# A change to a kernel

A Trainium2 kernel in Tile for eight cores. Each change is traced through the code before it is run; then its result is given, and at the end why.

## The inputs

From the reference program:

~~~python
D_MODEL = 2048
BATCH = 1
SEQ = 512
DEPTH = 1
POOL_WINDOWS = (2, 4, 8, 16)
POOL_GROUPS = 4
POOL_GROUP_DIM = D_MODEL // 16
POOL_WIDTH = POOL_GROUPS * POOL_GROUP_DIM
GDN_HEAD_DIM = 128
GDN_HEADS = (3 * D_MODEL // 8) // GDN_HEAD_DIM
GDN_WIDTH = GDN_HEADS * GDN_HEAD_DIM
GDN_CONV = 4
GDN_CHUNK = 64
LRU_BLOCK_DIM = 128
LRU_WIDTH = D_MODEL - POOL_WIDTH - GDN_WIDTH
LRU_BLOCKS = LRU_WIDTH // LRU_BLOCK_DIM
LRU_CONV = 4
LRU_C = 8.0
IN_SIZES = (POOL_WIDTH, GDN_WIDTH, GDN_WIDTH, GDN_WIDTH, GDN_WIDTH, GDN_HEADS, GDN_HEADS, LRU_WIDTH, LRU_WIDTH)
IN_COLS = POOL_WIDTH + 4 * GDN_WIDTH + 2 * GDN_HEADS + 2 * LRU_WIDTH
D_FF = 3 * D_MODEL
FFN_CONV = 3
EPS = 1e-6
kernel_name = 'hymba_pool_gdn_rglru_convffn'
~~~

The reference program's inputs, by name, type and shape, before any split over the cores:

~~~text
x: bfloat16 [1, 512, 2048]
norm1_w: bfloat16 [1, 2048]
w_in: bfloat16 [1, 2048, 5132]
pool_w: bfloat16 [1, 4, 128, 128]
pool_b: bfloat16 [1, 4, 128]
pool_scale: bfloat16 [1, 512]
gdn_conv_w: bfloat16 [1, 4, 2304]
gdn_a_log: bfloat16 [1, 6]
gdn_dt_bias: bfloat16 [1, 6]
gdn_norm_w: bfloat16 [1, 128]
lru_conv_w: bfloat16 [1, 4, 768]
lru_conv_b: bfloat16 [1, 768]
lru_wa: bfloat16 [1, 6, 128, 128]
lru_ba: bfloat16 [1, 768]
lru_wx: bfloat16 [1, 6, 128, 128]
lru_bx: bfloat16 [1, 768]
lru_lambda: bfloat16 [1, 768]
w_out: bfloat16 [1, 2048, 2048]
norm2_w: bfloat16 [1, 2048]
ffn_up: bfloat16 [1, 2048, 12288]
ffn_conv_w: bfloat16 [1, 3, 6144]
ffn_down: bfloat16 [1, 6144, 2048]
final_norm_w: bfloat16 [2048]
~~~

## The kernel

This version passes the check below. Parts that the changes do not touch are left out, as marked.

~~~python
import numpy as np
import ml_dtypes
from concourse import mybir
import concourse.bass as bass
from concourse.mybir import AluOpType as A, ActivationFunctionType as F
BF = mybir.dt.bfloat16
F32 = mybir.dt.float32
GROUPS = [list(range(8))]
ALL8 = ("core_a", "core_b", "hbm")
LEVELS = (1, 2, 4, 8, 16, 32, 64)
EPS = 1e-6
def input_shard_spec():
    return {
        "x": (None, ALL8, None),
        "w_out": (None, None, ALL8),
        "ffn_down": (None, ALL8, None),
        "ffn_conv_w": (None, None, ALL8),
    }
def const_tables():
# ... lines 20 to 27 stand in the diff
    for b in LEVELS[:-1]:
        masks.append(((q // b) % 2 == 0) & (p // b == q // b + 1))
    cb2 = np.stack(masks, 1).astype(ml_dtypes.bfloat16)
    sel = np.zeros((128, 4, 64))
    for j in range(4):
        for k in range(128):
            sel[k, j, 16 * j + k % 16] = 1
    m16 = np.zeros((128, 64), np.float32)
    for a in range(64):
# ... lines 37 to 46 stand in the diff
            for s in range(max(0, t - w + 1), t + 1):
                band[g, s, 0, t] += 1.0 / min(t + 1, w)
                band[g, s, 1, t] += 1.0 / w
            for s in range(t - w + 1, 0):
# ... lines 51 to 57 stand in the diff
    out = outs[0][0]
    V, S, G, T = nc.vector, nc.scalar, nc.gpsimd, nc.tensor
    dma = nc.sync.dma_start
    tabs = {k: nc.inline_tensor(v, name="tab_" + k) for k, v in const_tables().items()}
    pid = nc.sync.partition_id()
    h6 = pid % 6
    p4 = pid % 4
    win = ins["w_in"][0].rearrange("(k p) f -> p k f", p=128)
    up = ins["ffn_up"][0].rearrange("(k p) f -> p k f", p=128)
    with (
        tc.sbuf_pool(name="keep", bufs=1) as keep,
        tc.psum_pool(name="ps", bufs=1) as pp,
        tc.manual_schedule(engines={mybir.EngineType.Activation, mybir.EngineType.SP}),
    ):
        cnt = [0]
        def bank(i, dtype=F32, shape=None):
            cnt[0] += 1
            if shape is None:
                shape = [128, 512] if dtype == F32 else [128, 1024]
            return pp.tile(shape, dtype, name="bk%d_%d" % (i, cnt[0]), tag="bank%d" % i)
        rot = [0]
        def mm(dtype=F32, shape=None):
# ... lines 80 to 91 stand in the diff
        PT = kt([128, 57], F32, "PT")
        y2_all = kt([128, 8, 2, 512], BF, "y2_all")
        yg_all = kt([128, 8, 512], BF, "yg_all")
        x1_all = [kt([128, 8, 512], BF, "x1_all%d" % m) for m in range(2)]
        ss_all = kt([8, 512], F32, "ss_all")
        xr64 = kt([64, 8, 256], BF, "xr64")
        xo = kt([64, 8, 256], BF, "xo")
# ... lines 99 to 112 stand in the diff
        wb = {n: et([128, 16, 128], BF, "w_" + n) for n in ("q", "k", "v", "xr")}
        cb2 = et([128, 14, 128], BF, "cb2")
        band = et([128, 3, 128], BF, "band")
# ... lines 116 to 133 stand in the diff
        dma(out=prm[27:39, :], in_=ins["gdn_conv_w"][0].rearrange("t (j h c) -> t j h c", j=3, c=128)[:, :, bass.ds(h6, 1), :].rearrange("t j a c -> (t j a) c"))
        dma(out=prm[23:27, :], in_=ins["lru_conv_w"][0][:, bass.ds(c0, 128)])
        for r, nm in ((17, "lru_conv_b"), (18, "lru_ba"), (19, "lru_bx"), (20, "lru_lambda")):
            dma(out=prm[r:r + 1, :], in_=ins[nm][0:1, bass.ds(c0, 128)])
        dma(out=prm[21:22, :], in_=ins["pool_b"][0][bass.ds(p4, 1), :])
        dma(out=prm[22:23, :], in_=ins["pool_scale"][0:1, bass.ds(128 * p4, 128)])
# ... lines 140 to 147 stand in the diff
        dma(out=wawx[:, 0, :], in_=ins["lru_wa"][0][bass.ds(h6, 1)].rearrange("a p c -> (a p) c"))
        dma(out=wawx[:, 1, :], in_=ins["lru_wx"][0][bass.ds(h6, 1)].rearrange("a p c -> (a p) c"))
        dma(out=band[:], in_=tabs["band"][bass.ds(p4, 1)].rearrange("a p b c -> (a p) b c"))
        dma(out=poolw[:], in_=ins["pool_w"][0][bass.ds(p4, 1)].rearrange("a p c -> (a p) c"))
        def load_up(gv, i, t):
            dma(out=t[:], in_=up[:, :, bass.ds(6144 * gv + 256 * i + 768 * pid, 256)])
# ... lines 154 to 164 stand in the diff
            sems=9)
        cc = cc_cm.__enter__()
        sems = iter(cc.sems)
        def bcast(dst, src, **kw):
            s = next(sems)
# ... lines 170 to 201 stand in the diff
        col = lambda i: PT[:, i:i + 1]
        dg = et([128, 16, 128], BF, "dg")
        for t in range(4):
            for j in range(3):
                V.tensor_scalar(dg[:, 4 * j + t, :], ident, col(27 + 3 * t + j), None, A.mult)
            V.tensor_scalar(dg[:, 12 + t, :], ident, col(23 + t), None, A.mult)
# ... lines 208 to 230 stand in the diff
        pg = bank(5)
        T.matmul(pg[:, 0:4], lhsT=tri, rhs=gcol(GG), start=True, stop=True)
        T.matmul(pg[:, 4:8], lhsT=onesf, rhs=gcol(GG), start=True, stop=True)
        V.tensor_copy(gs[:, GC:GC + 2, :], pg[:, 0:8].rearrange("p (a b) -> p a b", a=2))
        V.tensor_tensor(gcol(KDS), gcol(GL), gcol(GC), A.subtract)
        S.activation(gcol(EG), gcol(GC), F.Exp)
        S.activation(gcol(KDS), gcol(KDS), F.Exp)
        S.activation(gcol(EGL), gcol(GL), F.Exp)
        V.tensor_tensor(gcol(KBS), gcol(BE), gcol(EG), A.mult)
        V.tensor_scalar(gcol(VBS), gcol(BE), 0.5, None, A.mult)
        trg = et([128, 4, 128], F32, "trg")
        idb = et([128, 4, 128], F32, "idb")
        egI = et([128, 4, 128], BF, "egI")
        for n in range(4):
            V.tensor_scalar(trg[:, n, :], tri, gs[:, GG, n:n + 1], None, A.mult)
        for n in range(4):
            V.tensor_scalar(idb[:, n, :], identf, gs[:, BE, n:n + 1], None, A.mult)
            G.tensor_scalar(egI[:, n, :], ident, gs[:, EGL, n:n + 1], None, A.mult)
        pgr = bank(6)
        T.matmul(pgr[:], lhsT=onesf, rhs=trg[:].rearrange("p n t -> p (n t)"), start=True, stop=True)
        pbr = bank(7)
        T.matmul(pbr[:], lhsT=onesf, rhs=idb[:].rearrange("p n t -> p (n t)"), start=True, stop=True)
        dua = et([128, 4, 128], F32, "dua")
        dla = et([128, 4, 128], F32, "dla")
        for n in range(4):
            V.tensor_scalar(dua[:, n, :], pgr[:, 128 * n:128 * n + 128], gs[:, GC, n:n + 1], 0.0, A.subtract, A.min)
            V.tensor_scalar(dla[:, n, :], pgr[:, 128 * n:128 * n + 128], gs[:, GC, n:n + 1], 0.0, A.subtract, A.max)
        DU = et([128, 4, 128], BF, "DU")
        DL = et([128, 4, 128], BF, "DL")
        DUb = et([128, 4, 128], BF, "DUb")
        DLb = et([128, 4, 128], BF, "DLb")
        DUi = et([128, 4, 128], BF, "DUi")
        eGr = et([128, 512], BF, "eGr")
        S.activation(DU[:], dua[:], F.Exp)
        S.activation(DL[:], dla[:], F.Exp, scale=-1.0)
        S.activation(eGr[:], pgr[:], F.Exp)
        V.tensor_tensor(DUb[:], DU[:], pbr[:].rearrange("p (n t) -> p n t", n=4), A.mult)
# ... lines 268 to 281 stand in the diff
        V.tensor_tensor(lp[:, 1:2], lp[:, 0:1], col(20), A.max)
        S.activation(lp[:, 2:3], lp[:, 1:2], F.Exp, scale=-1.0)
        S.activation(lp[:, 3:4], lp[:, 2:3], F.Ln, bias=one1)
        V.scalar_tensor_tensor(lp[:, 4:5], lp[:, 0:1], 0.0, lp[:, 3:4], A.max, A.add)
        V.tensor_scalar(lp[:, 5:6], lp[:, 4:5], -4.0, None, A.mult)
        V.tensor_scalar(lp[:, 6:7], lp[:, 4:5], 4.0, None, A.mult)
        hb = et([128, 4], F32, "hb")
# ... lines 289 to 298 stand in the diff
            p = mm()
# ... lines 300 to 336 stand in the diff
            T.matmul(pkk[:, c], lhsT=kT[:, c], rhs=kT[:, c], start=True, stop=True)
# ... lines 338 to 353 stand in the diff
            T.transpose(pkt[:, c], kT[:, c], ident)
        ktok = et([128, 4, 128], BF, "ktok")
        S.activation(ktok[:], pkt[:, 0:512].rearrange("p (n t) -> p n t", n=4), F.Copy)
# ... lines 357 to 384 stand in the diff
            rowst = Rt[:].rearrange("p n (j two b) -> p n j two b", two=2, b=b)
            nj = 64 // b
            py = bank(4, F32)
            pyv = py[:, 0:256].rearrange("p (n j b) -> p n j b", n=4, b=b)
            for n in range(4):
                T.matmul(pyv[:, n], lhsT=LB[b][:, n, :], rhs=rows[:, n, :, 1, :], start=True, stop=True)
            y = et([128, 4, 64], BF, "y%d" % (LEVELS.index(b) % 2))
            S.activation(y[:].rearrange("p n f -> p (n f)"), py[:, 0:256], F.Copy)
            if not last:
                pz = bank(5, F32)
                pzv = pz[:, 0:256].rearrange("p (n j b) -> p n j b", n=4, b=b)
                for n in range(4):
                    T.matmul(pzv[:, n], lhsT=UB[b][:, n, :], rhs=rowst[:, n, :, 0, :], start=True, stop=True)
                z = et([128, 4, 64], BF, "z%d" % (LEVELS.index(b) % 2))
                V.tensor_copy(z[:].rearrange("p n f -> p (n f)"), pz[:, 0:256])
            p1 = bank(6, F32)
            for n in range(4):
                T.matmul(p1[:, 64 * n:64 * n + 64], lhsT=Rt[:, n, :], rhs=y[:, n, :], start=True, stop=True)
            if not last:
                p2 = bank(7, F32)
                for n in range(4):
                    T.matmul(p2[:, 64 * n:64 * n + 64], lhsT=R[:, n, :], rhs=z[:, n, :], start=True, stop=True)
            for n in range(0, 4, 4):
                V.tensor_tensor(rows[:, :, :, 1, :], rows[:, :, :, 1, :],
                                p1[:, 0:256].rearrange("p (n j b) -> p n j b", n=4, b=b), A.subtract)
                if not last:
# ... lines 411 to 421 stand in the diff
        T.matmul(pi[:], lhsT=wawx[:, 1, :], rhs=xc[:], start=True, stop=True)
        tr = et([128, 512], F32, "tr")
        ti = et([128, 512], BF, "ti")
# ... lines 425 to 486 stand in the diff
            T.matmul(pw[n // 2][:, 256 * (n % 2):256 * (n % 2) + 256], lhsT=R[:, n, :], rhs=kv[:, n, :], start=True, stop=True)
        S.activation(wcu[:, 0:2, :], pw[0][:].rearrange("p (n t) -> p n t", n=2), F.Copy)
        V.tensor_copy(wcu[:, 2:4, :], pw[1][:].rearrange("p (n t) -> p n t", n=2))
        wc = lambda n: wcu[:, n, 0:128]
        uc = lambda n: wcu[:, n, 128:256]
        pA = bank(6)
        AT = et([128, 2, 128], BF, "AT")
        for n in (1, 2):
            T.matmul(pA[:, 128 * n - 128:128 * n], lhsT=wc(n), rhs=kd[:, n, :], start=True, stop=True)
        V.tensor_tensor(AT[:], egI[:, 1:3, :], pA[:, 0:256].rearrange("p (n t) -> p n t", n=2), A.subtract)
        st_ps = bank(7)
        SS = et([128, 3, 128], BF, "SS")
        for n in range(3):
            c = slice(128 * n, 128 * n + 128)
# ... lines 501 to 504 left out
        pQ = bank(5)
        for n in range(1, 4):
            T.matmul(pQ[:, 128 * n - 128:128 * n], lhsT=wc(n), rhs=att[:, n, :], start=True, stop=True)
        Qe = et([128, 3, 128], BF, "Qe")
        V.tensor_tensor(Qe[:], qd[:, 128:512].rearrange("p (n t) -> p n t", n=3), pQ[:, 0:384].rearrange("p (n t) -> p n t", n=3), A.subtract)
        po = bank(4)
        for n in range(4):
            c = slice(128 * n, 128 * n + 128)
# ... lines 513 to 528 stand in the diff
        og = et([128, 512], BF, "og")
        V.tensor_tensor(og[:], po[:], gz[:], A.mult)
        pon = bank(6)
        T.matmul(pon[:], lhsT=ones, rhs=osq[:], start=True, stop=True)
        lno = et([128, 512], F32, "lno")
        ro = et([128, 512], BF, "ro")
        S.activation(lno[:], pon[:], F.Ln, scale=1.0 / 128, bias=eps1)
        S.activation(ro[:], lno[:], F.Exp, scale=-0.5)
        yg = et([128, 512], BF, "yg")
        V.tensor_tensor(yg[:], og[:], ro[:], A.mult)
        bcast(yg_all[:], yg[:], repeat="R p f -> S p R f")
        x1s = [et([128, 512], BF, "x1s%d" % m) for m in range(2)]
        x1q = et([128, 2, 512], BF, "x1q")
        order = [("l", j) for j in range(6)] + [("p", j) for j in range(4)]
        po1 = [mm(), mm()]
        for m in range(2):
            mc = slice(128 * m, 128 * m + 128)
            for i, (kind, j) in enumerate(order):
                kk = j if kind == "p" else 10 + j
                T.matmul(po1[m][:], lhsT=wout[:, kk, mc], rhs=y2_all[:, j, 1 if kind == "p" else 0, :], start=(i == 0), stop=False)
            for r in range(8):
                T.matmul(po1[m][:, 64 * r:64 * r + 64], lhsT=xo[:, r, mc], rhs=ident[0:64, 0:64], start=False, stop=False)
        n2col = et([128, 2], F32, "n2col")
        n2r = et([2, 128], BF, "n2r")
        dma(out=n2r[:], in_=ins["norm2_w"][0].rearrange("(k p) -> k p", p=128)[bass.ds(2 * pid, 2), :])
        pn2 = bank(7, BF)
        T.transpose(pn2[:, 0:2], n2r[:], ident[0:2, 0:2])
        V.tensor_copy(n2col[:], pn2[:, 0:2])
        for m in range(2):
            mc = slice(128 * m, 128 * m + 128)
            for j in range(6):
                T.matmul(po1[m][:], lhsT=wout[:, 4 + j, mc], rhs=yg_all[:, j, :], start=False, stop=(j == 5))
            S.activation(x1s[m][:], po1[m][:], F.Copy, scale=n2col[:, m:m + 1])
            bcast(x1_all[m][:], x1s[m][:], repeat="R p f -> S p R f")
            V.tensor_copy(x1T[:, m, :], po1[m][:])
            V.tensor_tensor(x1q[:, m, :], x1T[:, m, :], x1T[:, m, :], A.mult)
        pq = bank(6)
        for m in range(2):
            T.matmul(pq[0:1, :], lhsT=ones[:, 0:1], rhs=x1q[:, m, :], start=(m == 0), stop=(m == 1))
        ssr = et([1, 512], F32, "ssr")
        V.tensor_copy(ssr[:], pq[0:1, :])
        bcast(ss_all[:], ssr[:], repeat="R p f -> S (R p) f")
        cc_cm.__exit__(None, None, None)
        early_cm.__exit__(None, None, None)
        late_cm = tc.sbuf_pool(name="late", bufs=1, reuse_waits="tile")
        late = late_cm.__enter__()
        lt = lambda shape, dtype, name: late.tile(shape, dtype, name=name, tag=name)
        down = lt([128, 6, 2048], BF, "down")
        for gv in range(2):
            for i in (1, 2):
                upw[gv][i] = lt([128, 16, 256], BF, "upw%d_%d" % (gv, i))
        y2f = y2_all[:].rearrange("p r a f -> p (r a f)")
# ... lines 581 to 586 stand in the diff
        dma(out=down[:], in_=ins["ffn_down"][0].rearrange("(k p) f -> p k f", p=128))
        for j in range(4):
            dma(out=fnw[16 * j:16 * j + 16, :], in_=ins["final_norm_w"][512 * j:512 * j + 512].partition_broadcast(16))
        pr2 = bank(7)
        T.matmul(pr2[:], lhsT=onesf[0:8, :], rhs=ss_all[:], start=True, stop=True)
        lr2 = lt([128, 512], F32, "lr2")
        r2 = lt([128, 512], BF, "r2")
        S.activation(lr2[:], pr2[:], F.Ln, scale=1.0 / 2048, bias=eps1)
        S.activation(r2[:], lr2[:], F.Exp, scale=-0.5)
        x1r = lt([128, 4, 256], BF, "x1r")
        px = bank(5, BF)
        for i in range(4):
# ... lines 599 to 604 stand in the diff
            nb[0] = (nb[0] + 1) % 7
            return bank(nb[0])
        for f in range(6):
            pgv = []
            for gv in range(2):
                p = fbank()
                for m in range(2):
                    for r in range(8):
                        T.matmul(p[:], lhsT=upw[gv][f // 2][:, 2 * r + m, 128 * (f % 2):128 * (f % 2) + 128], rhs=x1_all[m][:, r, :],
# ... lines 614 to 618 left out
            w3 = lambda t: col(39 + 6 * t + f)
            cv = lt([128, 512], BF, "cv%d" % (f % 2))
            V.tensor_scalar(cv[:], gp[:, 2:514], w3(2), None, A.mult)
            V.scalar_tensor_tensor(cv[:], gp[:, 1:513], w3(1), cv[:], A.mult, A.add)
            V.scalar_tensor_tensor(cv[:], gp[:, 0:512], w3(0), cv[:], A.mult, A.add)
            gl = lt([128, 512], BF, "gl%d" % (f % 2))
            S.activation(gl[:], cv[:], F.Gelu_apprx_tanh)
            vv = lt([128, 512], BF, "vv%d" % (f % 2))
            V.tensor_tensor(vv[:], pgv[1][:], r2[:], A.mult)
            V.tensor_tensor(act[f][:], vv[:], gl[:], A.mult)
        vpid = nc.vector.partition_id()
# ... lines 630 to 639 stand in the diff
                    if j % 2:
                        S.activation(part[:, 512 * j:512 * j + 512], p[:], F.Copy)
                    else:
                        V.tensor_copy(part[:, 512 * j:512 * j + 512], p[:])
                own = part[:, bass.ds(vpid * 256, 256)]
                V.tensor_tensor(own, own, x1r[:, t, :], A.add)
# ... lines 646 to 658 stand in the diff
                fo = lt([64, 512], BF, "fo%d" % t)
                V.scalar_tensor_tensor(fo[:], pf[0:64, :], fs[:, 2:3], fnw[:], A.mult, A.mult)
                s = next(sems)
                inc = cc.remote_dma_broadcast_einops(e4[t][:], fo[:], remote_sem=s, repeat="R p f -> S p R f")
# ... lines 663 to 666 stand in the diff
~~~

## The check

Each version is built for the chip and then run in the instruction-level simulator with its race detector on. The run must end, and the outputs must be finite and agree with the reference within bounds. A version can fail by a data race, a semaphore race, a deadlock, NaN or inf, wrong values, a read of memory that it has not written, or a refusal by the build. The simulator fills memory that was never written with NaN and refuses most reads of bytes that still belong to an earlier tile. Tile gives a tile its slot at its first write; tiles of one tag take their slots in the order in which the code first writes them, while other ready work may be reordered; a deadlock over slots is found when the kernel is built.

## Change 1, to the kernel above

~~~diff
--- before.py
+++ after.py
@@ -20,8 +20,7 @@
     p = np.arange(128)[:, None]
     q = np.arange(128)[None, :]
     ident = (p == q)
-    cf = np.stack([(p <= q), np.ones((128, 128)), (p % 64 == q % 64), ident], 1).astype(np.float32)
-    cb1 = np.stack([ident, np.ones((128, 128))], 1).astype(ml_dtypes.bfloat16)
+    cb1 = ident.astype(ml_dtypes.bfloat16)
     masks = [(p <= q)]
     for b in LEVELS:
         masks.append(((p // b) % 2 == 0) & (q // b == p // b + 1))
@@ -37,10 +36,13 @@
         for b in range(64):
             if a % 16 == b % 16:
                 m16[a, b] = 1
-    absel = np.zeros((12, 6, 2), np.float32)
+    absel = np.zeros((13, 6, 3), np.float32)
     for h in range(6):
         absel[h, h, 0] = 1
         absel[6 + h, h, 1] = 1
+        absel[12, h, 2] = 1
+    oh12 = np.zeros((13, 128), np.float32)
+    oh12[12] = 1
     band = np.zeros((4, 128, 3, 128))
     for g, w in enumerate((2, 4, 8, 16)):
         for t in range(128):
@@ -51,7 +53,7 @@
                 band[g, 128 + s, 2, t] += 1.0 / w
             band[g, t, 0, t] -= 1
             band[g, t, 1, t] -= 1
-    return dict(cf=cf, cb1=cb1, cb2=cb2, sel=sel.astype(ml_dtypes.bfloat16), m16=m16, absel=absel,
+    return dict(oh12=oh12, cb1=cb1, cb2=cb2, sel=sel.astype(ml_dtypes.bfloat16), m16=m16, absel=absel,
                 band=band.astype(ml_dtypes.bfloat16))
 def kernel(tc, ins, outs):
     nc = tc.nc
@@ -80,12 +82,14 @@
             rot[0] = (rot[0] + 1) % 4
             return bank(rot[0], dtype, shape)
         kt = lambda shape, dtype, name: keep.tile(shape, dtype, name=name, tag=name)
-        cf = kt([128, 4, 128], F32, "cf")
-        cb1 = kt([128, 2, 128], BF, "cb1")
+        ident = kt([128, 128], BF, "ident")[:]
+        ones = kt([128, 128], BF, "ones")[:]
+        onesf = kt([128, 128], F32, "onesf")[:]
         sel = kt([128, 4, 64], BF, "sel")
         m16 = kt([64, 64], F32, "m16")
-        absel = kt([12, 2], F32, "absel")
-        eps_t = kt([128, 4], F32, "eps_t")
+        absel = kt([13, 3], F32, "absel")
+        oh12 = kt([13, 128], F32, "oh12")
+        eps_t = kt([128, 5], F32, "eps_t")
         prm = kt([57, 128], BF, "prm")
         n1r = kt([16, 128], BF, "n1r")
         n1 = kt([128, 16], F32, "n1")
@@ -99,14 +103,13 @@
         wout = kt([128, 16, 256], BF, "wout")
         upw = [[kt([128, 16, 256], BF, "upw%d_%d" % (gv, i)) if i < 1 else None for i in range(3)] for gv in range(2)]
         x1T = kt([128, 2, 512], BF, "x1T")
-        tri, onesf, fold, identf = (cf[:, i, :] for i in range(4))
-        ident, ones = cb1[:, 0, :], cb1[:, 1, :]
         early_cm = tc.sbuf_pool(name="early", bufs=1, reuse_waits="tile")
         early = early_cm.__enter__()
-        shared = {"xt": "P0", "dua": "P0", "lnt_k": "P0", "la": "P0", "ssr": "P0", "sq": "P1", "dla": "P1", "lnt_q": "P1",
-                  "m2": "P1", "xs": "P2", "trg": "P2", "tr": "P2", "ab_all": "P3", "idb": "P3", "nth": "P3",
-                  "lnm": "P4", "lno": "P4", "bi": "P5", "x1q": "P5", "w_q": "W0", "w_pool": "W0", "w_k": "W1", "w_gr": "W1",
-                  "w_v": "W2", "w_z": "W2"}
+        shared = {"xt": "P0", "dua": "P0", "la": "P0", "ssr": "P0", "dla": "P1", "lnt_q": "P1",
+                  "m2": "P1", "sq": "P2", "trg": "P2", "tr": "P2", "idb": "P3", "nth": "P3",
+                  "lnm": "P4", "lno": "P4", "lnt_k": "P4", "bi": "P5", "x1q": "P5", "lrs": "P5",
+                  "w_k": "W0", "w_gr": "W0", "w_q": "W1", "w_z": "W1", "w_v": "W2", "w_pool": "W2",
+                  "sqt_q": "sqt_k", "rk_q": "rk_k", "uT": "s_k", "u": "tq", "dT": "tv", "osq": "tz", "og": "zz", "hh": "ti"}
         et = lambda shape, dtype, name: early.tile(shape, dtype, name=name, tag=shared.get(name, name))
         xt = et([128, 1024], BF, "xt")
         wab = et([128, 16, 12], BF, "wab")
@@ -116,18 +119,19 @@
         poolw = et([128, 128], BF, "poolw")
         wawx = et([128, 2, 128], BF, "wawx")
         alog = et([128, 2], BF, "alog")
-        hTm = [et([128, 8, 64], BF, "hTm%d" % i) for i in range(2)]
+        hTm = [et([128, 4, 2, 64], BF, "hTm%d" % i) for i in range(2)]
         hT = [et([128, 8, 8, 64], BF, "hT%d" % i) for i in range(2)]
-        ab_all = et([12, 8, 64], F32, "ab_all")
+        ab_all = et([13, 8, 64], F32, "ab_all")
         xin = ins["x"][0]
         for h in range(2):
             dma(out=xt[64 * h:64 * h + 64, :], in_=xin[:, 1024 * h:1024 * h + 1024])
+        S.dma_start(out=ident, in_=tabs["cb1"][:, :])
         S.dma_start(out=n1r[:], in_=ins["norm1_w"][0].rearrange("(k p) -> k p", p=128))
-        S.dma_start(out=cb1[:], in_=tabs["cb1"][:, :, :])
-        S.dma_start(out=cf[:], in_=tabs["cf"][:, :, :])
+        S.preload_act_table_set("natural_log_exp_and_others")
         dma(out=wab[:], in_=win[:, :, 3584:3596])
-        dma(out=wb["q"][:], in_=win[:, :, bass.ds(512 + 128 * h6, 128)])
+        dma(out=wb["k"][:], in_=win[:, :, bass.ds(1280 + 128 * h6, 128)])
         dma(out=absel[:], in_=tabs["absel"][:, bass.ds(h6, 1), :].rearrange("p a b -> p (a b)"))
+        dma(out=oh12[:], in_=tabs["oh12"][:, :])
         dma(out=alog[:, 0:1], in_=ins["gdn_a_log"][0:1, bass.ds(h6, 1)].partition_broadcast(128).rearrange("p a b -> p (a b)"))
         dma(out=alog[:, 1:2], in_=ins["gdn_dt_bias"][0:1, bass.ds(h6, 1)].partition_broadcast(128).rearrange("p a b -> p (a b)"))
         c0 = 128 * h6
@@ -140,8 +144,8 @@
         dma(out=prm[0:16, :], in_=ins["norm2_w"][0].rearrange("(k p) -> k p", p=128))
         dma(out=prm[16:17, :], in_=ins["gdn_norm_w"][0:1, :])
         dma(out=prm[39:57, :], in_=ins["ffn_conv_w"][0].rearrange("t (m c) -> (t m) c", c=128))
+        dma(out=wb["q"][:], in_=win[:, :, bass.ds(512 + 128 * h6, 128)])
         dma(out=cb2[:], in_=tabs["cb2"][:, :, :])
-        dma(out=wb["k"][:], in_=win[:, :, bass.ds(1280 + 128 * h6, 128)])
         dma(out=wb["v"][:], in_=win[:, :, bass.ds(2048 + 128 * h6, 128)])
         dma(out=xr64[:], in_=xin.rearrange("r (s f) -> r s f", s=8))
         dma(out=wb["xr"][:], in_=win[:, :, bass.ds(3596 + 128 * h6, 128)])
@@ -154,11 +158,14 @@
         def load_w(name, src):
             wb[name] = et([128, 16, 128], BF, "w_" + name)
             dma(out=wb[name][:], in_=src)
+        G.memset(ones, 1.0)
+        G.memset(onesf, 1.0)
+        V.memset(eps_t[:, 4:5], 4 * EPS)
         V.memset(eps_t[:, 0:1], EPS)
         V.memset(eps_t[:, 1:2], 1.0)
         V.memset(eps_t[:, 2:3], float(np.log(0.5)))
         V.memset(eps_t[:, 3:4], float(np.log(128.0 ** -0.5)))
-        eps1, one1, lnhalf, lnq = (eps_t[:, i:i + 1] for i in range(4))
+        eps1, one1, lnhalf, lnq, eps4 = (eps_t[:, i:i + 1] for i in range(5))
         cc_cm = tc.collective(
             replica_groups=GROUPS,
             shared_outs=[hT[0][:], hT[1][:], ab_all[:], xo[:], y2_all[:], yg_all[:], x1_all[0][:], x1_all[1][:], ss_all[:]],
@@ -170,32 +177,42 @@
             inc = cc.remote_dma_broadcast_einops(dst, src, remote_sem=s, **kw)
             cc.wait_inc(s, inc, acquire=[dst])
         sq = et([128, 1024], BF, "sq")
-        st = et([128, 4], F32, "st")
-        S.activation(sq[:], xt[:], F.Square, accum_out=st[:, 0:1])
-        ps = bank(4)
-        T.matmul(ps[:, 0:1], lhsT=fold, rhs=st[:, 0:1], start=True, stop=True)
-        S.activation(st[:, 1:2], ps[:, 0:1], F.Ln, bias=eps1, scale=1.0 / 2048)
-        S.activation(st[:, 2:3], st[:, 1:2], F.Exp, scale=-0.5)
-        xs = et([128, 1024], BF, "xs")
-        V.tensor_scalar(xs[:], xt[:], st[:, 2:3], None, A.mult)
+        zc = et([128, 13], F32, "zc")
+        fold = et([128, 64], F32, "fold")
+        V.memset(zc[:], 0.0)
+        S.activation(sq[:], xt[:], F.Square, accum_out=zc[:, 12:13])
+        V.tensor_tensor(fold[:], ident[:, 0:64], ident[:, 64:128], A.add)
+        pst = [bank(6, BF), bank(4, BF)]
+        for b in range(8):
+            T.transpose(pst[b // 4][:, 128 * (b % 4):128 * (b % 4) + 128], xt[:, 128 * b:128 * b + 128], ident)
         pn = bank(5, BF)
         T.transpose(pn[:, 0:16], n1r[:], ident[0:16, 0:16])
         V.tensor_copy(n1[:], pn[:, 0:16])
-        pst = bank(6, BF)
-        for b in range(8):
-            T.transpose(pst[:, 128 * b:128 * b + 128], xs[:, 128 * b:128 * b + 128], ident)
-        pv = pst[:].rearrange("p (b h r) -> p b h r", b=8, h=2)
-        for h in range(2):
-            V.tensor_tensor(hTm[h][:], pv[:, :, h, :], n1[:, 8 * h:8 * h + 8].unsqueeze(2).to_broadcast([128, 8, 64]), A.mult)
-        bcast(hT[0][:], hTm[0][:], repeat="R p k f -> S p R k f")
+        n1v = n1[:].rearrange("p (h b) -> p b h", h=2)
+        for i in range(2):
+            V.tensor_tensor(hTm[i][:], pst[i][:, 0:512].rearrange("p (b h r) -> p b h r", b=4, h=2),
+                            n1v[:, 4 * i:4 * i + 4, :].unsqueeze(3).to_broadcast([128, 4, 2, 64]), A.mult)
+        bcast(hT[0][:], hTm[0][:].rearrange("p b h r -> p (b h) r"), repeat="R p k f -> S p R k f")
         psab = bank(7)
+        T.matmul(psab[0:13, 0:64], lhsT=zc[:], rhs=fold[:], start=True, stop=False)
         for k in range(16):
-            T.matmul(psab[0:12, 0:64], lhsT=wab[:, k, :], rhs=hTm[k // 8][:, k % 8, :], start=(k == 0), stop=(k == 15))
-        abm = et([12, 64], F32, "abm")
-        V.tensor_copy(abm[:], psab[0:12, 0:64])
+            T.matmul(psab[0:12, 0:64], lhsT=wab[:, k, :], rhs=hTm[(k % 8) // 4][:, k % 4, k // 8, :], start=False, stop=(k == 15))
+        abm = et([13, 64], F32, "abm")
+        V.tensor_copy(abm[:], psab[0:13, 0:64])
         bcast(ab_all[:], abm[:], repeat="R p f -> S p R f")
-        bcast(hT[1][:], hTm[1][:], repeat="R p k f -> S p R k f")
-        bcast(xo[:], xr64[:], rearrange="R p S f -> S p R f")
+        bcast(hT[1][:], hTm[1][:].rearrange("p b h r -> p (b h) r"), repeat="R p k f -> S p R k f")
+        abf = ab_all[:].rearrange("p r f -> p (r f)")
+        prs = bank(6)
+        T.matmul(prs[:], lhsT=oh12[:], rhs=abf, start=True, stop=True)
+        lrs = et([128, 512], F32, "lrs")
+        rs = et([128, 512], F32, "rs")
+        S.activation(lrs[:], prs[:], F.Ln, scale=1.0 / 2048, bias=eps1)
+        S.activation(rs[:], lrs[:], F.Exp, scale=-0.5)
+        tri = et([128, 128], F32, "tri")
+        identf = et([128, 128], F32, "identf")
+        V.tensor_copy(tri[:], cb2[:, 0, :])
+        V.tensor_copy(identf[:], ident)
+        tri, identf = tri[:], identf[:]
         pprm = bank(5, BF)
         T.transpose(pprm[:, 0:57], prm[:], ident[0:57, 0:57])
         V.tensor_copy(PT[:], pprm[:, 0:57])
@@ -208,23 +225,26 @@
         gs = et([128, 20, 4], F32, "gs")
         gcol = lambda i: gs[:, i, :]
         pab = bank(4)
-        abf = ab_all[:].rearrange("p r f -> p (r f)")
-        pabv = pab[:, 0:8].rearrange("p (n c) -> p n c", c=2)
+        pabv = pab[:, 0:12].rearrange("p (n c) -> p n c", c=3)
         for n in range(4):
             T.matmul(pabv[:, n, :], lhsT=abf[:, 128 * n:128 * n + 128], rhs=absel[:], start=True, stop=True)
         al = et([128, 4], F32, "al")
         V.tensor_copy(al[:, 0:2], alog[:])
         S.activation(al[:, 2:3], al[:, 0:1], F.Exp)
         V.tensor_scalar(al[:, 3:4], al[:, 2:3], -1.0, None, A.mult)
-        XA, XN, AB, E1, L1, SPL, GG, GC, GL, NB, EB, BE, EG, KBS, KDS, EGL, VBS = range(17)
-        V.tensor_scalar(gcol(XA), pabv[:, :, 0], al[:, 1:2], None, A.add)
+        XA, XN, AB, E1, L1, SPL, GG, GC, GL, NB, EB, BE, EG, KBS, KDS, EGL, VBS, RS = range(18)
+        S.activation(gcol(RS), pabv[:, :, 2], F.Ln, scale=1.0 / 2048, bias=eps1)
+        S.activation(gcol(RS), gcol(RS), F.Exp, scale=-0.5)
+        V.tensor_tensor(gcol(XA), pabv[:, :, 0], gcol(RS), A.mult)
+        V.tensor_tensor(gcol(NB), pabv[:, :, 1], gcol(RS), A.mult)
+        V.tensor_scalar(gcol(XA), gcol(XA), al[:, 1:2], None, A.add)
         V.tensor_scalar(gcol(XN), gcol(XA), -1.0, None, A.mult)
         V.tensor_tensor(gcol(AB), gcol(XA), gcol(XN), A.max)
         S.activation(gcol(E1), gcol(AB), F.Exp, scale=-1.0)
         S.activation(gcol(L1), gcol(E1), F.Ln, bias=one1)
         V.scalar_tensor_tensor(gcol(SPL), gcol(XA), 0.0, gcol(L1), A.max, A.add)
         V.tensor_scalar(gcol(GG), gcol(SPL), al[:, 3:4], None, A.mult)
-        V.tensor_scalar(gcol(NB), pabv[:, :, 1], -1.0, 80.0, A.mult, A.min)
+        V.tensor_scalar(gcol(NB), gcol(NB), -1.0, 80.0, A.mult, A.min)
         S.activation(gcol(EB), gcol(NB), F.Exp)
         V.tensor_scalar(gcol(EB), gcol(EB), 1.0, None, A.add)
         V.reciprocal(gcol(BE), gcol(EB))
@@ -268,14 +288,6 @@
         for n in range(4):
             V.tensor_scalar(DLb[:, n, :], DL[:, n, :], gs[:, BE, n:n + 1], None, A.mult)
         bc4 = lambda m: m.unsqueeze(1).to_broadcast([128, 4, 128])
-        DMU, DML = {}, {}
-        for i, b in enumerate(LEVELS):
-            DMU[b] = et([128, 4, 128], BF, "DMU%d" % b) if b < 64 else None
-            DML[b] = et([128, 4, 128], BF, "DML%d" % b)
-        for i, b in enumerate(LEVELS):
-            if b < 64:
-                G.tensor_tensor(DMU[b][:], DUb[:], bc4(cb2[:, 1 + i, :]), A.mult)
-                G.tensor_tensor(DML[b][:], DLb[:], bc4(cb2[:, 8 + i, :]), A.mult)
         G.tensor_tensor(DUi[:], DU[:], bc4(cb2[:, 0, :]), A.mult)
         lp = et([128, 8], F32, "lp")
         V.tensor_scalar(lp[:, 0:1], col(20), -1.0, None, A.mult)
@@ -289,10 +301,11 @@
         V.tensor_scalar(hb[:, 0:2], PT[:, 18:20], 0.5, None, A.mult)
         V.tensor_scalar(hb[:, 2:3], col(16), 0.5, None, A.mult)
         def proj(name, pbank):
-            for k in range(16):
-                T.matmul(pbank[:], lhsT=wb[name][:, k, :], rhs=hT[k // 8][:, :, k % 8, :], start=(k == 0), stop=(k == 15))
+            ks = [k for i in range(2) for k in range(16) if (k % 8) // 4 == i]
+            for i, k in enumerate(ks):
+                T.matmul(pbank[:], lhsT=wb[name][:, k, :], rhs=hT[(k % 8) // 4][:, :, (k % 4) * 2 + k // 8, :], start=(i == 0), stop=(i == 15))
         raw = {}
-        for n in ("q", "k", "v", "xr"):
+        for n in ("k", "q", "v", "xr"):
             raw[n] = et([128, 515], BF, "raw_" + n)
             G.memset(raw[n][:, 0:3], 0.0)
         def conv4(name, j):
@@ -300,37 +313,34 @@
             for t in range(4):
                 T.matmul(p[:], lhsT=dg[:, 4 * j + t, :], rhs=raw[name][:, t:t + 512], start=(t == 0), stop=(t == 3))
             return p
-        silu_qk = {}
         pj = {}
-        pj["q"] = mm(); proj("q", pj["q"])
-        V.tensor_copy(raw["q"][:, 3:515], pj["q"][:])
-        load_w("pool", win[:, :, bass.ds(128 * p4, 128)])
-        pj["k"] = mm(); proj("k", pj["k"])
-        load_w("gr", win[:, :, bass.ds(4364 + 128 * h6, 128)])
-        V.tensor_copy(raw["k"][:, 3:515], pj["k"][:])
-        pc = {}
-        pc["q"] = conv4("q", 0)
-        pc["k"] = conv4("k", 1)
-        for n in ("q", "k"):
-            silu_qk[n] = et([128, 512], BF, "s_" + n)
-            S.activation(silu_qk[n][:], pc[n][:], F.Silu)
-        qk = {}
-        tmp = {}
-        for n in ("k", "q"):
+        def project(n):
+            pj[n] = mm()
+            proj(n, pj[n])
+            V.tensor_tensor(raw[n][:, 3:515], pj[n][:], rs[:], A.mult)
+        def l2norm(n, src, eps, bk, b=None):
             sqt = et([128, 512], BF, "sqt_" + n)
-            V.tensor_tensor(sqt[:], silu_qk[n][:], silu_qk[n][:], A.mult)
-            pss = bank(4 if n == "k" else 5)
+            V.tensor_tensor(sqt[:], src[:], src[:], A.mult)
+            pss = bank(bk) if bk is not None else mm()
             T.matmul(pss[:], lhsT=ones, rhs=sqt[:], start=True, stop=True)
             lnt = et([128, 512], F32, "lnt_" + n)
-            S.activation(lnt[:], pss[:], F.Ln, bias=eps1)
+            S.activation(lnt[:], pss[:], F.Ln, bias=eps)
             rk = et([128, 512], BF, "rk_" + n)
-            if n == "k":
+            if b is None:
                 S.activation(rk[:], lnt[:], F.Exp, scale=-0.5)
             else:
-                S.activation(rk[:], lnt[:], F.Exp, scale=-0.5, bias=lnq)
-            qk[n] = et([128, 512], BF, "n_" + n)
-            V.tensor_tensor(qk[n][:], silu_qk[n][:], rk[:], A.mult)
-        kT, qT = qk["k"], qk["q"]
+                S.activation(rk[:], lnt[:], F.Exp, scale=-0.5, bias=b)
+            o = et([128, 512], BF, "n_" + n)
+            V.tensor_tensor(o[:], src[:], rk[:], A.mult)
+            return o
+        project("k")
+        load_w("gr", win[:, :, bass.ds(4364 + 128 * h6, 128)])
+        pck = conv4("k", 1)
+        sk = et([128, 512], BF, "s_k")
+        S.preload_act_table_set("silu_and_others")
+        S.activation(sk[:], pck[:], F.Silu)
+        S.preload_act_table_set("natural_log_exp_and_others")
+        kT = l2norm("k", sk, eps1, 4)
         pkk = bank(6)
         for n in range(4):
             c = slice(128 * n, 128 * n + 128)
@@ -338,16 +348,30 @@
         kkb = et([128, 4, 128], BF, "kkb")
         S.activation(kkb[:], pkk[:].rearrange("p (n t) -> p n t", n=4), F.Copy)
         UB, LB = {}, {}
-        UB, LB = DMU, dict(DML)
-        LB[64] = et([128, 4, 128], BF, "LB64")
+        for b in LEVELS[:-1]:
+            UB[b] = et([128, 4, 128], BF, "UB%d" % b)
+            LB[b] = et([128, 4, 128], BF, "LB%d" % b)
+        U = et([128, 4, 128], BF, "U")
+        L = et([128, 4, 128], BF, "L")
         R = et([128, 4, 128], BF, "R")
         Rt = et([128, 4, 128], BF, "Rt")
-        V.tensor_tensor(UB[1][:], kkb[:], DMU[1][:], A.mult)
-        V.tensor_tensor(LB[1][:], kkb[:], DML[1][:], A.mult)
+        LB[64] = L
+        def blocks(e, b):
+            i = LEVELS.index(b)
+            e.tensor_tensor(LB[b][:], L[:], bc4(cb2[:, 8 + i, :]), A.mult)
+            e.tensor_tensor(UB[b][:], U[:], bc4(cb2[:, 1 + i, :]), A.mult)
+        V.tensor_tensor(L[:], kkb[:], DLb[:], A.mult)
+        V.tensor_tensor(U[:], kkb[:], DUb[:], A.mult)
+        blocks(V, 1)
         V.tensor_tensor(R[:], bc4(ident), UB[1][:], A.subtract)
-        V.tensor_tensor(LB[2][:], kkb[:], DML[2][:], A.mult)
         V.tensor_tensor(Rt[:], bc4(ident), LB[1][:], A.subtract)
-        V.tensor_tensor(UB[2][:], kkb[:], DMU[2][:], A.mult)
+        blocks(V, 2)
+        blocks(G, 4)
+        blocks(G, 8)
+        blocks(V, 16)
+        blocks(V, 32)
+        V.memset(L[0:64, :, :], 0.0)
+        V.memset(L[64:128, :, 64:128], 0.0)
         pkt = bank(7, BF)
         for n in range(4):
             c = slice(128 * n, 128 * n + 128)
@@ -357,28 +381,22 @@
         kv = et([128, 4, 256], BF, "kv")
         kd = et([128, 4, 128], BF, "kd")
         pb3 = lambda i: gs[:, i, :].unsqueeze(2).to_broadcast([128, 4, 128])
-        pj["v"] = mm(); proj("v", pj["v"])
-        V.tensor_copy(raw["v"][:, 3:515], pj["v"][:])
+        project("q")
         load_w("z", win[:, :, bass.ds(2816 + 128 * h6, 128)])
+        project("v")
+        load_w("pool", win[:, :, bass.ds(128 * p4, 128)])
         dma(out=wout[:], in_=ins["w_out"][0].rearrange("(k p) f -> p k f", p=128))
         dma(out=sel[:], in_=tabs["sel"][:, :, :])
         dma(out=m16[:], in_=tabs["m16"][0:64, :])
         for gv in range(2):
             load_up(gv, 0, upw[gv][0])
+        pcq = conv4("q", 0)
         pcv = conv4("v", 2)
-        pj["xr"] = mm(); proj("xr", pj["xr"])
-        V.tensor_copy(raw["xr"][:, 3:515], pj["xr"][:])
-        pcx = conv4("xr", 3)
-        tv = et([128, 512], BF, "tv")
-        S.activation(tv[:], pcv[:], F.Tanh, scale=0.5)
-        v2 = et([128, 512], BF, "v2")
-        V.scalar_tensor_tensor(v2[:], tv[:], 1.0, pcv[:], A.add, A.mult)
-        xc = et([128, 512], BF, "xc")
-        S.activation(xc[:], pcx[:], F.Identity, bias=col(17))
-        for b in (4, 16, 8, 32):
-            e = G if b in (4, 16) else V
-            e.tensor_tensor(LB[b][:], kkb[:], DML[b][:], A.mult)
-            e.tensor_tensor(UB[b][:], kkb[:], DMU[b][:], A.mult)
+        S.preload_act_table_set("gelu_apprx_tanh_and_others")
+        tq = et([128, 512], BF, "tq")
+        S.activation(tq[:], pcq[:], F.Tanh, scale=0.5)
+        q2 = et([128, 512], BF, "q2")
+        V.scalar_tensor_tensor(q2[:], tq[:], 1.0, pcq[:], A.add, A.mult)
         def inv_level(b):
             last = b == 64
             rows = R[:].rearrange("p n (j two b) -> p n j two b", two=2, b=b)
@@ -411,11 +429,18 @@
                     V.tensor_tensor(rowst[:, :, :, 0, :], rowst[:, :, :, 0, :],
                                     p2[:, 0:256].rearrange("p (n j b) -> p n j b", n=4, b=b), A.subtract)
         inv_level(2)
+        tv = et([128, 512], BF, "tv")
+        S.activation(tv[:], pcv[:], F.Tanh, scale=0.5)
+        v2 = et([128, 512], BF, "v2")
+        V.scalar_tensor_tensor(v2[:], tv[:], 1.0, pcv[:], A.add, A.mult)
         G.tensor_tensor(kv[:, :, 0:128], ktok[:], pb3(KBS), A.mult)
         G.tensor_tensor(kd[:], ktok[:], pb3(KDS), A.mult)
-        V.tensor_tensor(DML[64][:], kkb[:], DLb[:], A.mult)
-        V.memset(LB[64][:], 0.0)
-        V.tensor_copy(LB[64][64:128, :, 0:64], DML[64][64:128, :, 0:64])
+        inv_level(4)
+        project("xr")
+        pcx = conv4("xr", 3)
+        xc = et([128, 512], BF, "xc")
+        S.activation(xc[:], pcx[:], F.Identity, bias=col(17))
+        inv_level(8)
         pr = mm()
         T.matmul(pr[:], lhsT=wawx[:, 0, :], rhs=xc[:], start=True, stop=True)
         pi = mm()
@@ -425,62 +450,40 @@
         nth = et([128, 512], F32, "nth")
         S.activation(tr[:], pr[:], F.Tanh, scale=0.5, bias=hb[:, 0:1])
         S.activation(ti[:], pi[:], F.Tanh, scale=0.5, bias=hb[:, 1:2])
-        inv_level(4)
+        pvt = mm(BF)
+        for n in range(4):
+            c = slice(128 * n, 128 * n + 128)
+            T.transpose(pvt[:, c], v2[:, c], ident)
+        V.tensor_tensor(kv[:, :, 128:256], pvt[:, 0:512].rearrange("p (n t) -> p n t", n=4), pb3(VBS), A.mult)
+        inv_level(16)
         S.activation(nth[:], tr[:], F.Tanh, scale=lp[:, 6:7], bias=lp[:, 6:7])
         ixc = et([128, 512], BF, "ixc")
         V.scalar_tensor_tensor(ixc[:], ti[:], 1.0, xc[:], A.add, A.mult)
-        pvt = mm(BF)
-        for n in range(4):
-            c = slice(128 * n, 128 * n + 128)
-            T.transpose(pvt[:, c], v2[:, c], ident)
-        inv_level(8)
-        V.tensor_tensor(kv[:, :, 128:256], pvt[:, 0:512].rearrange("p (n t) -> p n t", n=4), pb3(VBS), A.mult)
+        pj["gr"] = mm(); proj("gr", pj["gr"])
+        gr = et([128, 512], BF, "gr")
+        V.tensor_tensor(gr[:], pj["gr"][:], rs[:], A.mult)
+        ggr = et([128, 512], BF, "ggr")
+        pj["z"] = mm(); proj("z", pj["z"])
+        zz = et([128, 512], BF, "zz")
+        V.tensor_tensor(zz[:], pj["z"][:], rs[:], A.mult)
+        inv_level(32)
+        S.activation(ggr[:], gr[:], F.Gelu_apprx_tanh)
+        tz = et([128, 512], BF, "tz")
+        gz = et([128, 512], BF, "gz")
+        S.activation(tz[:], zz[:], F.Tanh, scale=0.5)
+        V.scalar_tensor_tensor(gz[:], tz[:], 1.0, zz[:], A.add, A.mult)
+        G.tensor_scalar(gz[:], gz[:], hb[:, 2:3], None, A.mult)
+        S.preload_act_table_set("natural_log_exp_and_others")
+        inv_level(64)
+        qT = l2norm("q", q2, eps4, None, lnq)
+        qd = et([128, 512], BF, "qd")
+        G.tensor_tensor(qd[:], qT[:], eGr[:], A.mult)
         pat = mm()
         for n in range(4):
             c = slice(128 * n, 128 * n + 128)
             T.matmul(pat[:, c], lhsT=kT[:, c], rhs=qT[:, c], start=True, stop=True)
         att = et([128, 4, 128], BF, "att")
         V.tensor_tensor(att[:], pat[:].rearrange("p (n t) -> p n t", n=4), DUi[:], A.mult)
-        qd = et([128, 512], BF, "qd")
-        G.tensor_tensor(qd[:], qT[:], eGr[:], A.mult)
-        pj["gr"] = mm(); proj("gr", pj["gr"])
-        ggr = et([128, 512], BF, "ggr")
-        inv_level(16)
-        S.activation(ggr[:], pj["gr"][:], F.Gelu_apprx_tanh)
-        pj["z"] = mm(); proj("z", pj["z"])
-        tz = et([128, 512], BF, "tz")
-        gz = et([128, 512], BF, "gz")
-        pj["pool"] = mm(); proj("pool", pj["pool"])
-        uT = et([128, 512], BF, "uT")
-        V.tensor_copy(uT[:], pj["pool"][:])
-        pu = mm(BF)
-        for n in range(4):
-            T.transpose(pu[:, 128 * n:128 * n + 128], uT[:, 128 * n:128 * n + 128], ident)
-        u = et([128, 4, 128], BF, "u")
-        V.tensor_copy(u[:], pu[:, 0:512].rearrange("p (n c) -> p n c", n=4))
-        inv_level(32)
-        S.activation(tz[:], pj["z"][:], F.Tanh, scale=0.5)
-        V.scalar_tensor_tensor(gz[:], tz[:], 1.0, pj["z"][:], A.add, A.mult)
-        V.tensor_scalar(gz[:], gz[:], hb[:, 2:3], None, A.mult)
-        pd = mm()
-        for n in range(4):
-            c = slice(128 * n, 128 * n + 128)
-            T.matmul(pd[:, c], lhsT=u[:, n, :], rhs=band[:, 0 if n == 0 else 1, :], start=True, stop=(n == 0))
-            if n:
-                T.matmul(pd[:, c], lhsT=u[:, n - 1, :], rhs=band[:, 2, :], start=False, stop=True)
-        dT = et([128, 512], BF, "dT")
-        V.tensor_copy(dT[:], pd[:])
-        py_ = mm()
-        T.matmul(py_[:], lhsT=poolw[:], rhs=dT[:], start=True, stop=True)
-        y2 = et([128, 2, 512], BF, "y2")
-        V.tensor_scalar(y2[:, 1, :], py_[:], col(21), col(22), A.add, A.mult)
-        inv_level(64)
-        la = et([128, 512], F32, "la")
-        S.activation(la[:], tr[:], F.Exp, scale=lp[:, 5:6], bias=lp[:, 5:6])
-        m2 = et([128, 512], F32, "m2")
-        V.tensor_tensor(m2[:], la[:], la[:], A.mult)
-        V.scalar_tensor_tensor(m2[:], m2[:], 1.0, nth[:], A.add, A.mult)
-        V.tensor_scalar(m2[:], m2[:], 1e-18, None, A.max)
         pw = [bank(4), bank(5)]
         wcu = et([128, 4, 256], BF, "wcu")
         for n in range(4):
@@ -513,16 +516,43 @@
             T.matmul(po[:, c], lhsT=uc(n), rhs=att[:, n, :], start=True, stop=(n == 0))
             if n:
                 T.matmul(po[:, c], lhsT=SS[:, n - 1, :], rhs=Qe[:, n - 1, :], start=False, stop=True)
+        pj["pool"] = mm(); proj("pool", pj["pool"])
+        uT = et([128, 512], BF, "uT")
+        V.tensor_tensor(uT[:], pj["pool"][:], rs[:], A.mult)
+        pu = mm(BF)
+        for n in range(4):
+            T.transpose(pu[:, 128 * n:128 * n + 128], uT[:, 128 * n:128 * n + 128], ident)
+        u = et([128, 4, 128], BF, "u")
+        V.tensor_copy(u[:], pu[:, 0:512].rearrange("p (n c) -> p n c", n=4))
+        pd = mm()
+        for n in range(4):
+            c = slice(128 * n, 128 * n + 128)
+            T.matmul(pd[:, c], lhsT=u[:, n, :], rhs=band[:, 0 if n == 0 else 1, :], start=True, stop=(n == 0))
+            if n:
+                T.matmul(pd[:, c], lhsT=u[:, n - 1, :], rhs=band[:, 2, :], start=False, stop=True)
+        dT = et([128, 512], BF, "dT")
+        V.tensor_copy(dT[:], pd[:])
+        py_ = mm()
+        T.matmul(py_[:], lhsT=poolw[:], rhs=dT[:], start=True, stop=True)
+        y2 = et([128, 2, 512], BF, "y2")
+        V.tensor_scalar(y2[:, 1, :], py_[:], col(21), col(22), A.add, A.mult)
+        la = et([128, 512], F32, "la")
+        S.activation(la[:], tr[:], F.Exp, scale=lp[:, 5:6], bias=lp[:, 5:6])
+        m2 = et([128, 512], F32, "m2")
+        V.tensor_tensor(m2[:], la[:], la[:], A.mult)
+        V.scalar_tensor_tensor(m2[:], m2[:], 1.0, nth[:], A.add, A.mult)
+        V.tensor_scalar(m2[:], m2[:], 1e-18, None, A.max)
         mh = et([128, 512], BF, "mh")
         lnm = et([128, 512], F32, "lnm")
         S.activation(lnm[:], m2[:], F.Ln)
         S.activation(mh[:], lnm[:], F.Exp, scale=0.5, bias=lnhalf)
         V.memset(mh[:, 0:1], 0.5)
         bi = et([128, 512], F32, "bi")
-        V.tensor_tensor(bi[:], mh[:], ixc[:], A.mult)
+        G.tensor_tensor(bi[:], mh[:], ixc[:], A.mult)
         hh = et([128, 512], BF, "hh")
         V.tensor_tensor_scan(hh[:], la[:], bi[:], 0.0, A.mult, A.add)
         V.tensor_tensor(y2[:, 0, :], hh[:], ggr[:], A.mult)
+        bcast(xo[:], xr64[:], rearrange="R p S f -> S p R f")
         bcast(y2_all[:], y2[:], repeat="R p a f -> S p R a f")
         osq = et([128, 512], BF, "osq")
         S.activation(osq[:], po[:], F.Square)
@@ -581,6 +611,7 @@
         e3 = [y2f[:, 2048 * i:2048 * i + 2048] for i in range(4)]
         e4 = [lt([64, 8, 512], BF, "e4_%d" % i) for i in range(4)]
         fnw = lt([64, 512], BF, "fnw")
+        V.tensor_copy(upw[0][1][0:1, 0, 0:1], x1T[0:1, 1, 0:1])
         for i in (1, 2):
             for gv in range(2):
                 load_up(gv, i, upw[gv][i])
@@ -599,6 +630,7 @@
             for m in range(2):
                 T.transpose(px[:, 256 * i + 128 * m:256 * i + 128 * m + 128], x1T[:, m, 128 * i:128 * i + 128], ident)
         V.tensor_copy(x1r[:].rearrange("p i c -> p (i c)"), px[:])
+        S.preload_act_table_set("gelu_apprx_tanh_and_others")
         act = [lt([128, 512], BF, "act%d" % f) for f in range(6)]
         nb = [0]
         def fbank():
@@ -630,10 +662,11 @@
         with tc.collective(replica_groups=GROUPS, shared_outs=e3 + [t[:] for t in e4], sems=8) as cc:
             sems = iter(cc.sems)
             outv = out.rearrange("(t R i) (j f) -> t j i R f", t=4, R=8, j=4)
-            for t in range(4):
+            S.preload_act_table_set("natural_log_exp_and_others")
+            def down_tile(t):
                 part = lt([128, 2048], BF, "part%d" % (t % 2))
                 for j in range(4):
-                    p = bank(4 * (t % 2) + j)
+                    p = bank(j)
                     for f in range(6):
                         T.matmul(p[:], lhsT=act[f][:, 128 * t:128 * t + 128], rhs=down[:, f, 512 * j:512 * j + 512],
                                  start=(f == 0), stop=(f == 5))
@@ -646,13 +679,14 @@
                 s = next(sems)
                 inc = cc.remote_dma_broadcast_einops(e3[t], part[:], remote_sem=s, rearrange="R (S i) f -> S (R i) f")
                 cc.wait_inc(s, inc, acquire=[e3[t]])
-                pf = bank(4 * (t % 2))
+            def final_tile(t):
+                pf = bank(4 + 2 * (t % 2))
                 for j in range(4):
                     T.matmul(pf[0:64, :], lhsT=sel[:, j, :], rhs=e3[t][:, 512 * j:512 * j + 512], start=(j == 0), stop=(j == 3))
                 fs = lt([64, 4], F32, "fs%d" % t)
                 fsq = lt([64, 512], BF, "fsq%d" % (t % 2))
                 S.activation(fsq[:], pf[0:64, :], F.Square, accum_out=fs[:, 0:1])
-                pf2 = bank(4 * (t % 2) + 1)
+                pf2 = bank(5 + 2 * (t % 2))
                 T.matmul(pf2[0:64, 0:1], lhsT=m16[:], rhs=fs[:, 0:1], start=True, stop=True)
                 S.activation(fs[:, 1:2], pf2[0:64, 0:1], F.Ln, scale=1.0 / 2048, bias=eps_t[0:64, 0:1])
                 S.activation(fs[:, 2:3], fs[:, 1:2], F.Exp, scale=-0.5)
@@ -663,4 +697,9 @@
                 cc.wait_inc(s, inc, acquire=[e4[t][:]])
                 for j in range(4):
                     dma(out=outv[t, j], in_=e4[t][16 * j:16 * j + 16, :, :])
+            down_tile(0)
+            for t in range(1, 4):
+                down_tile(t)
+                final_tile(t - 1)
+            final_tile(3)
         late_cm.__exit__(None, None, None)
~~~

### Trace

1. The hunks, in diff order.
- Tables: `cf` goes, `cb1` becomes 2-D ident, `absel` becomes [13,6,3], `oh12` is new.
- Keep pool: `ident`, `ones`, `onesf`, `oh12` are tiles; `eps_t` has 5 columns.
- The tag map `shared` is rewritten; `hTm` is [128,4,2,64], `ab_all` [13,8,64].
- Loads are reordered, memsets added, table preloads added.
- The norm is deferred: `zc`, `fold`, `psab` 13 rows, `rs`, `RS`.
- `DMU`/`DML` become `UB`/`LB` masks of `L`/`U`, and `L` doubles as `LB[64]`.
- Projections, pool branch, LRU tail and the `xo` broadcast move.
- `upw[0][1]` gets a one-element write; the down and final tiles are pipelined with banks 0-3 and 4-7.

2. Tables. `cb1 = ident.astype(...)` is [128,128], read as `tabs["cb1"][:, :]`. `oh12` is [13,128] into a [13,128] tile. The `absel` slice `[:, ds(h6,1), :]` gives [13,1,3], merged to [13,3]. Removed names: `cf`, `fold` (old), `tri`, `identf`. The new `tri` and `identf` are copied from `cb2[:,0,:]` (mask `p <= q`) and `ident`, before `dg` and `pg`. `sel` and `m16` stay.

3. Deferred norm. `zc` is zeroed, then `accum_out=zc[:, 12:13]` holds the sum of squares for partition p = 64h+r over 1024 columns. `fold[p,r] = ident[p,r] + ident[p,64+r]`, so `zc.T @ fold` gives zeros in rows 0-11 and the row sum over both halves in row 12. Both operands are F32. The 16 bf16 matmuls then add to rows 0-11 with `start=False`. The first matmul has start and writes rows 0-12, so the bits of columns 0-63 are set in that quadrant and the later ones add. `stop` falls on k=15 over 12 rows only; `last_mm` has no effect on the chip by the Trainium skill's PSUM page. Row 12 is complete after the first matmul. The `abm` copy follows the last matmul. Would the builder track row 12 as an open group? No printed line refuses it.

4. Transposes. `pst[b // 4][:, 128*(b%4)...]`: block b holds columns 128b of each half; output partition is the feature and column is 64h+r. The view is "p (b h r)" with b=4, h=2. The feature block is k = 8h+b. `n1v` is "p (h b) -> p b h", [128,8,2]; slice 4i..4i+4 unsqueezed to [128,4,2,1], broadcast to [128,4,2,64]. That matches. `wab` k uses `hTm[(k%8)//4][:, k%4, k//8, :]`: i=(k%8)//4, b=k%4, h=k//8. For k=13: i=1, b=1, h=1, feature block 8+5. Correct. In `proj`, index `(k%4)*2 + k//8` matches "(b h)". `ks` lists 16 values: 0-3, 8-11, 4-7, 12-15, with start at 0 and stop at 15. Correct.

5. Broadcast shapes. Source [128,8,64], destination hT [128,8,8,64], "S p R k f": unchanged. `ab_all` is [13,8,64] from [13,64]. `oh12` picks row 12 onto all 128 partitions: `prs` = sumsq by token. `rs` = exp(-0.5 ln(x/2048+eps)). Token order in `abf` is r*64+f, the order used by `hT[:, :, k, :]`. `ab_all` now has its own tag, and as a shared_out that is safe against reuse. The `xs` tile is gone.

6. Gates. `pabv` is 12 columns as (n c) with c=3; matmul lhsT `abf[:,128n:...]` is [13,128], rhs [13,3]. Column 2 gives sumsq. XA = a·RS + bias, NB = b·RS, then `-1, min 80`. `range(18)` names 18 columns of the 20 in `gs`. Each VectorE op has at most one PSUM input. Correct.

7. Every raw is multiplied by `rs` (k, q, v, xr, gr, z, pool). The raw q is no longer Silu: `q2 = (tanh(q/2)+1)*q = 2·silu(q)`. Then l2norm uses eps4 = 4·EPS: 2s/sqrt(4ss+4eps) = s/sqrt(ss+eps). Correct. `conv4` order: k uses j=1, q 0, v 2, xr 3, matching `dg`.

8. Tags and slots, bufs=1. A slot is released after all accesses of its earlier tile, so each later first write waits on them. P0: xt, dua, la, ssr. `dua` is written after xt's transposes; `la` comes after `S.activation(DU...)`; ssr is last. P1: dla, lnt_q, m2, in code order. P2: sq, trg, tr. `tr` is [128,512] F32 and is last read by `la`. P3: idb, nth; idb is read by the pbr matmul. P4: lnt_k, lnm, lno; P5: lrs, bi, x1q. W0: w_k, then w_gr loaded after `project("k")`. W1: w_q, then w_z loaded after `project("q")`. W2: w_v, then pool after `project("v")`. Each load follows in code the last reader.

9. The other sharings. sqt_q in sqt_k, rk_q in rk_k: k is finished by then. uT in "s_k": `sk` is read last by l2norm k. `u` in "tq": tq is read by q2. dT in "tv": read by v2. `osq` in "tz": read by gz. `og` in "zz": read by gz. `hh` in "ti": ti is read by `ixc`, which precedes `hh`. Sizes: zz [128,512] bf16 equals og; u is [128,4,128] bf16. Could a cycle arise with the in-order queues on ACT and SP? `load_w("z")` on SP waits on PE work of `project("q")`, which needs w_q, loaded earlier. `project("q")` needs hT and w_q, both ahead. `load_w("gr")` precedes it and waits on project k.

10. The SP queue and collectives. Is `w_pool` loaded ahead of `wout`, with a wait on `project("v")`, whose `w_v` load is in the initial list? Yes. `wout`, `sel`, `m16` and `upw` come afterwards. `project("xr")` uses `wb["xr"]`, loaded initially. No cycle appears. `bcast(xo...)` moved after `hh`; `xo` is read by the `po1` loop after it. Semaphores: `sems=9` and nine calls: hT0, ab, hT1, xo, y2, yg, x1 twice, ss. Nine.

11. PSUM banks. `mm` rotates over banks 0-3: rot goes to 1 first. pk=1, conv k=2, then q=3, v=0, pcq=1, pcv=2, and xr=3, pcx=0. pcv in bank 2 is read by v2 after inv_level(2). pcq in 1 is read by q2. Then pr=1, pi=2 (v2 read pcv earlier in code), pvt=3, gr=0, z=1, l2norm q pss=2, pat=3, pool=0, pu=1, pd=2, py_=3. Then `po1`=[0,1]. `pool` in 0 was read into uT, pu in 1 into u. inv_level uses 4-7: is `pkt` in bank 7 read before inv_level(2)'s p2? `ktok` reads it in code before. `pkk` in 6 goes to kkb. `pgr` in 6 and `pbr` in 7 are read by eGr and DUb/DLb work earlier. `po` in bank 4 stays live to `og`, while `pool` uses 0-3. Nothing else takes bank 4 in between; pn2 is 7 and pon 6. Clear.

12. Early banks: pst in 6 and 4, pn 5, psab 7, prs 6, pprm 5, pab 4, pg 5. All consumed in order. prs in bank 6 waits for hTm[0]'s read.

13. L and U. DLb exists after `DL*BE`. `L = kkb*DLb`, `U = kkb*DUb`; the level masks then select. `LB[b]` for b=1..32 uses `cb2[:, 8+i]`. The index: `masks[0]` is p<=q, 1..7 the seven U masks, 8..13 the six L masks, 14 in all. i reaches 5, so 13. In range. `LB[64] = L`: memsets clear rows 0-63 and rows 64-127 columns 64-127, leaving [64:128, 0:64]. These come after `blocks(G,...)` reads of L in program order, so the write waits on them. Old LB[64] had the same remaining region. UB has no 64 and `last` skips it.

Is `V.memset(L[64:128, :, 64:128], 0.0)` legal? It starts at partition 64, a quadrant start. VectorE operands with two SBUF inputs start at partition 0 throughout.

14. `fold[:] = ident[:, 0:64] + ident[:, 64:128]` mixes bf16 inputs to F32: legal. `G.tensor_scalar(gz...)` and `G.tensor_tensor(bi...)` read only SBUF. `mh`, `ixc`, `gz`, `qT`, `eGr` are SBUF. `blocks(G,4)` is SBUF too.

`ones` is bf16 memset on G; first read is in l2norm. `onesf` is read by pg.

15. Activation tables. `preload_act_table_set("silu_and_others")` before Silu, then back. Tanh runs under the gelu set; Identity and Copy are fillers by the Trainium skill's ScalarE page. Whether that set holds tanh it does not say; the same page says a load is normally put before each activation that needs one, so a preload is a hint. `Exp` for l2norm q follows the reload. ACT is scheduled in code order, so the preloads stay in place.

16. Late pool. `V.tensor_copy(upw[0][1][0:1,0,0:1], x1T[0:1,1,0:1])` makes the first write of upw0_1 wait on x1T; `load_up` then overwrites it after that write. With `reuse_waits="tile"`, the slot's first write now is VectorE's, and the DMA is ordered by WAW. upw1_1, upw0_2 and the rest carry their own waits. The value is overwritten in full by the load of [128,16,256].

17. Tail. `down_tile(t)` uses banks 0-3; `final_tile(t)` uses 4/5 for even t and 6/7 for odd. Are the late FFN `fbank` banks 0-6 released? Each is consumed. `part%d` alternates: part0 at t=2 waits for t=0's remote send, which `wait_inc` follows. The semaphores are issued as d0,d1,f0,d2,f1,d3,f2,f3: eight `next(sems)`, eight available. Each core uses the same order. `e3[t]` is waited in `down_tile(t)`, read in `final_tile(t)`. `s` and `inc` are local to each function, `fs` is named per t, and `fo` too. `acquire=[e3[t]]` precedes the final reads.

Cross-core: e3 lies over `y2_all`, which is read before `po1`. A peer may send e3 only after the new collective is entered; that context is unchanged and its lead-in lines are printed with no change.

18. Space. Removed early: cf, the second half of cb1, xs, DMU/DML extras and tags. Added: rs 2 KiB, fold, zc, U, L, gr, zz, q2, tri and identf 0.5 KiB each. DMU and DML (13 tiles, 13 KiB) become UB/LB (12) plus U and L. `LB64` is dropped. Growth is near balanced, with sharings saving about 8 KiB; the total cannot be formed here.

19. Unwritten reads. `absel` row 12 is set in the table. `raw` columns 0-2 are memset for all four. `zc` is memset whole before the accum write on ACT; both write column 12, so they are ordered. `y2[:, 0/1]` are both written before the broadcast. `v2` feeds pvt after its write. `hb` exists before gz.

20. Weighing. Every changed path closes on its lines. The riskiest new access is the deferred `rs` through row 12 of `ab_all`, closed by `zc`'s memset, `start=True` over 13 rows, and `oh12[12] = 1`. Next is the in-place clearing of `L`, closed by its place after all `blocks` calls. A residual risk lies in slot order under the ACT and SP manual queues, and in the unseen pool total. The forecast is a pass.

Verdict before the run: it passes the check (chance of passing: 77 in 100).

### Result

The version passed the check.

## Why change 1 passed

A near version deadlocked:

~~~text
concourse.bass_interp.DeadlockException: Deadlock detected!
Core 0, ins I-956, BassTilePoolBoundary (release boundary of pool early) from kernel.py::602 deadlocked waiting for instruction I-970, InstTensorCopy from kernel.py::614 to complete in instruction I-956
Core 0, ins I-956, BassTilePoolBoundary (release boundary of pool early) from kernel.py::602 deadlocked waiting for instruction I-1720, BassTileRelease from test.py::544 to start in instruction I-956
Core 0, ins I-957, BassTilePoolBoundary (alloc boundary of pool late) from kernel.py::604 deadlocked waiting for instruction I-956, BassTilePoolBoundary (release boundary of pool early) from kernel.py::602 to start in instruction I-957
[cut]
~~~

From that version to this one:

~~~diff
--- before.py
+++ after.py
@@ -612,5 +612,5 @@
         e4 = [lt([64, 8, 512], BF, "e4_%d" % i) for i in range(4)]
         fnw = lt([64, 512], BF, "fnw")
-        V.tensor_copy(upw[0][1][0:1, 0, 0:1], x1s[1][0:1, 0:1])
+        V.tensor_copy(upw[0][1][0:1, 0, 0:1], x1T[0:1, 1, 0:1])
         for i in (1, 2):
             for gv in range(2):
~~~

The easiest place to break was the new copy placed after the pools change hands: `V.tensor_copy(upw[0][1][0:1, 0, 0:1], x1T[0:1, 1, 0:1])`. Its destination comes from `late`, which is entered after `early_cm.__exit__(None, None, None)`. Its source is `x1T = kt(...)`, a tile of `keep`, so it adds no reader to `early`.

The near version read `x1s[1][0:1, 0:1]`, an `et` tile of `early`. Counting from the hunk header, the copy is its line 614, the message's I-970. The message gives these links:

- I-956, the release boundary of `early`, waits for I-970 and for the tile release I-1720 (likely that of `x1s1`).
- I-957, the alloc boundary of `late`, waits for I-956.

The closing link is likely in the cut part: I-970 writes a `late` tile and so waits for I-957. The one changed operand removes I-970 from the waits of I-956.

The deciding rule is that `early` is released only after every access to its tiles, and `late` is allocated only after that release. It comes from the message; the code shows which pool owns each tile. Row 12 of `ab_all` and the clearing of `L` also hold, as the trace found.

On a chip. No chip run of this version is shown, and a pass in the simulator leaves that open.

The trace in hindsight. The forecast was right. Step 16 came nearest: it quoted the copy and its write order, but never asked which pool owns the source, and step 20 ranked other risks higher.

- Step 17, "read before `po1`": the matmuls into `po1` themselves read `y2_all`. They still precede the exit of `early`.
- Step 17, "`e3[t]` is waited in `down_tile(t)`": `cc.wait_inc` there only declares the count and holds no engine; the matmuls of `final_tile(t)` that read `e3[t]` are what wait for it. The order is the same.
- Step 18, "Removed early: cf, the second half of cb1": both were `kt` tiles of `keep`, and that half returns as `ones`, 256 bytes a partition.

Step 16's "carry their own waits" and step 17's entry rule for the new collective rest on unseen builder behaviour. The pass settles the space total and the slot order under the ACT and SP queues.

To carry over. When an instruction after a pool exit writes a tile of the pool that takes its place, check that each source lives in a pool still open: a source from the closed pool makes its release wait on an instruction that itself needs the new pool.
